# A change to a kernel

A Trainium2 kernel in raw Bass. Each change is traced through the code before it is run; then its result is given, and at the end why.

## The inputs

From the reference program:

~~~python
D_MODEL = 1024
BATCH = 1
SEQ = 1024
DEPTH = 1
DEC_BATCH = 8
DEC_SEQ = 1
PAST_LEN = 1024
PAGE_SIZE = 128
MIX_W = D_MODEL
LRU_W = MIX_W // 2
LRU_BLOCKS = 8
LRU_BW = LRU_W // LRU_BLOCKS
CONV_W = 4
LRU_C = 8.0
N_HEADS = 8
HEAD_DIM = (MIX_W - LRU_W) // N_HEADS
ATT_W = N_HEADS * HEAD_DIM
N_KV_HEADS = 2
KV_GROUP = N_HEADS // N_KV_HEADS
ROT_DIM = HEAD_DIM // 4
ROPE_THETA = 500000.0
IDX_HEADS = 4
IDX_DIM = 64
TOPK_MAX = 256
Q_BLOCK = 128
D_FF = -(-8 * D_MODEL // (3 * 256)) * 256
EPS = 1e-6
IN_SIZES = (LRU_W, LRU_W, ATT_W, N_KV_HEADS * HEAD_DIM, N_KV_HEADS * HEAD_DIM,
            IDX_HEADS * IDX_DIM, IDX_DIM, IDX_HEADS)
IN_W = sum(IN_SIZES)
kernel_name = 'hymba_rglru_dsa_decode_step'
~~~

The reference program's inputs, by name, type and shape:

~~~text
x_prompt: float32 [1, 1024, 1024]
x_sample: float32 [8, 1, 1024]
cache_k: float32 [1, 80, 128, 2, 64]
cache_v: float32 [1, 80, 128, 2, 64]
cache_ik: float32 [1, 80, 128, 64]
state_h: float32 [1, 8, 512]
state_conv: float32 [1, 8, 3, 512]
page_table: int32 [8, 8]
c_prompt: float32 [1, 1024]
c_sample: float32 [8, 1024]
ada_w: float32 [1, 1024, 6144]
ada_b: float32 [1, 6144]
ln1_g: float32 [1, 1024]
w_in: float32 [1, 1024, 2116]
conv_w: float32 [1, 4, 512]
conv_b: float32 [1, 512]
lru_wa: float32 [1, 8, 64, 64]
lru_ba: float32 [1, 512]
lru_wx: float32 [1, 8, 64, 64]
lru_bx: float32 [1, 512]
lru_lambda: float32 [1, 512]
q_norm_g: float32 [1, 64]
k_norm_g: float32 [1, 64]
gn_lru_g: float32 [1, 512]
gn_att_g: float32 [1, 512]
w_out: float32 [1, 1024, 1024]
ln2_g: float32 [1, 1024]
w_gate: float32 [1, 1024, 2816]
w_up: float32 [1, 1024, 2816]
w_down: float32 [1, 2816, 1024]
~~~

## The kernel

This version passes the check below. Parts that the changes do not touch are left out, as marked.

~~~python
from contextlib import ExitStack
import numpy as np
import concourse.bass as bass
from concourse import mybir
P = 128
ALU = mybir.AluOpType
ACT = mybir.ActivationFunctionType
AX = mybir.AxisListType
F32 = mybir.dt.float32
F32R = mybir.dt.float32r
BF16 = mybir.dt.bfloat16
I32 = mybir.dt.int32
D = 1024
KD = D // P
T = 1024
NB = 8
NTOK = T + NB
# ... lines 18 to 20 left out
NTT = T // P
ALLT = NTT + 1
LRU = 512
# ... lines 24 to 36 left out
EPS = 1e-6
# ... lines 38 to 40 left out
FIRST_SEL = TOPK // P
C_ID, C_CAUS, C_ONE, C_E4, C_E4T, C_M4, C_E8, C_E8T, C_ROPE = 0, 128, 256, 384, 416, 424, 428, 492, 500
C_SEL = C_ROPE + ALLT * 2 * HALF
C_ALL = C_SEL + 9
V_LN1, V_LN2, V_CW, V_CB, V_BA, V_BX, V_LAM, V_GL, V_GA, V_ADA = 0, 8, 16, 32, 36, 40, 44, 48, 52, 56
V_ALL = 104
# ... lines 47 to 54 left out
S_OFF = {}
# ... lines 56 to 61 left out
SEL = [(i, P, P * (i + 1), S_OFF[i]) for i in range(FIRST_SEL, NTT)] + [(NTT, NB, NKEY, S_DEC)]
NSEL = len(SEL)
SEL_ACT = 4
KEY_BITS = 32
Y_SPLIT = 5
Y_AFTER = (10, 13, 17, 19, 21)
# ... lines 68 to 73 stand in the diff
def first_item(n):
    return 1 + key_count(n) + min(n + 1, NG - 1)
def q_item(n):
    return 0 if n == 0 else first_item(n - 1) - 1
def key_count(n):
# ... lines 79 to 84 stand in the diff
    ctx = ExitStack()
    with ctx:
        def sb(name, shape, dt=F32):
            return ctx.enter_context(nc.sbuf_tensor(name, shape, dt))
        def sem(name):
            return ctx.enter_context(nc.semaphore(name))
        consts = sb("consts", [P, C_ALL])
        ident = consts[:, C_ID:C_ID + P]
        caus = consts[:, C_CAUS:C_CAUS + P]
        ones = consts[:, C_ONE:C_ONE + P]
        vec = sb("vec", [P, V_ALL])
        stT = sb("stT", [P, P])
        gqk = sb("gqk", [P, 2, HD])
        cT = sb("cT", [P, KD, 32])
        mod = sb("mod", [P, 48, 1 + NB])
        g1p = sb("g1p", [P, KD, 1 + NB])
        wbd = sb("wbd", [P, 2, LT, P])
        nsp = sb("nsp", [P, 4, LT])
        sp2 = sb("sp2", [P, 3, LT])
        pt_sb = sb("pt_sb", [1, NB * PG], I32)
        lasts = sb("lasts", [P, 80])
        keyK = sb("keyK", [P, NSEL], I32)
        keyC = sb("keyC", [P, NSEL], I32)
        keyX = sb("keyX", [P, NSEL], I32)
        keyM = sb("keyM", [P, NSEL], I32)
        keep = sb("keep", [P, NSEL], I32)
        keyN = sb("keyN", [P, NSEL], I32)
        keyL = sb("keyL", [P, 2, NSEL], I32)
        bit = sb("bit", [P, 1], I32)
        limit = sb("limit", [P, NSEL])
        negb = sb("negb", [P, 1])
        cnt = sb("cnt", [P, NSEL])
        rstd = sb("rstd", [P, ALLT, NH + NKV])
        nb = sb("nb", [P, 2 * GRP])
        dsm = sb("dsm", [64, 8])
        iwc = sb("iwc", [32, 8])
# ... lines 121 to 129 stand in the diff
        A_X = RP + 100480
        hH = at("hH", [P, KD, NTOK], RH, F32R)
# ... lines 132 to 142 stand in the diff
        vrows = at("vrows", [V_ALL, P], RP + 94848)
        strows = at("strows", [P, P], RP + 95360)
        grow = at("grow", [1, P], RP + 95872)
# ... lines 146 to 152 stand in the diff
        RING = RP + 60352
        wraw = [at(f"wraw{i}", [P, KD, P], RING + 4096 * i) for i in range(SLOTS)]
        wH = [at(f"wH{i}", [P, KD, P], RING + 12288 + 8192 * i, F32R) for i in range(SLOTS)]
        wL = [at(f"wL{i}", [P, KD, P], RING + 12288 + 8192 * i + 4096, F32R) for i in range(SLOTS)]
# ... lines 157 to 162 left out
        rt5 = at("rt5", [P, 4, ALLT * (NH + NKV) * HALF], RING)
        ipg = [at(f"ipg{off}_{i}", [P, PG, HD], off + 2048 * i) for off, n in
               ((RP + 123840, 4), (RING + 12288, 2), (RING + 32768, 2)) for i in range(n)]
# ... lines 166 to 169 left out
        qsq = at("qsq", [P, ALLT, QK], Q5)
        junk = at("junk", [P, S_ALL], RP + 27648, BF16)
        eqb = at("eqb", [P, NKEY], RP + 29760)
        preb = at("preb", [P, NKEY], RP + 33920)
        xr = at("xr", [P, LT, NTOK + 3], Q5)
        gel = at("gel", [P, LT, NTOK], Q5 + 16576)
        adb = [at(f"adb{i}", [P, KD, 512], RH + 16384 * i) for i in range(2)]
        mrowb = [at(f"mrowb{i}", [P, 512], RH + 32768 + 2048 * i) for i in range(2)]
        kT = at("kT", [P, NKV, 2, T], RH, F32R)
        stk = at("stk", [P, NH, 2, HD], RH + 16384)
        qT = at("qT", [P, NH, P], RH + 20480, F32R)
        lg = [at(f"lg{i}", [P, T], RH + 24576 + 4096 * i) for i in range(2 * GRP)]
        pT = [at(f"pT{i}", [P, GRP * P], Q5 + 2048 * i) for i in range(4)]
        v1 = at("v1", [P, NTT, NKV, 2 * HD], RP + 27648)
        cmask = at("cmask", [P, 2 * P], RP + 35840)
        rs = at("rs", [HD, GRP * P], RP + 36864)
        xconv = [at(f"xconv{i}", [P, NTOK], RH + 36864 + 4160 * i) for i in range(LT)]
        gates = [[at(f"lru{i}_{n}", [P, NTOK], (RH + 53504, RH)[i] + 4160 * n) for n in range(3)] for i in range(2)]
        ctmp = at("ctmp", [P, T], RING + 32768)
        lrow = at("lrow", [80, P], RP + 132544)
        attT = at("attT", [P, ALLT, LT, P], RP)
        kpg = [at(f"kpg{i}", [P, PG, P], RING + 4096 * i) for i in range(NB)]
        vpg = [at(f"vpg{i}", [P, PG, P], Q5 + 8192 + 4096 * i if i < 2 else RH + 34816 + 4096 * (i - 2))
               for i in range(NB)]
        kbT = [at(f"kbT{i}", [P, NKEY], RH + 16384 + 4160 * i) for i in range(2)]
        qb = at("qb", [P, NB, 72], RH + 24704)
        knew = at("knew", [P, NB], RH + 27008)
        dlg = at("dlg", [64, NKEY], RH + 27072)
        dpT = at("dpT", [P, PG, 64], RH + 31232)
        ddg = at("ddg", [64, 64], RH + 33280)
        ptl = at("ptl", [NB, 64], RH + 33536)
        nsq = [at(f"nsq{i}", [P, NTOK], RP + 39328 + 4160 * i) for i in range(2)]
        nr = [at(f"nr{i}", [P, NTOK], RP + 47648 + 4160 * i) for i in range(2)]
        nt = [at("nt", [P, NTOK], RP + 55968), nsq[0]]
        mixH = at("mixH", [P, KD, NTOK], RH, F32R)
        mixL = at("mixL", [P, KD, NTOK], RH + KD * NTOK * 4, F32R)
        h2H = at("h2H", [P, KD, NTOK], RH, F32R)
        h2L = at("h2L", [P, KD, NTOK], RH + KD * NTOK * 4, F32R)
        aH = at("aH", [P, 4, NTOK], RP, F32R)
        aL = at("aL", [P, 4, NTOK], RP + 16512, F32R)
        sg = at("sg", [P, NTOK], RP + 33024)
        af = at("af", [P, NTOK], RP + 47648)
        yo = [at(f"yo{i}", [P, D], RH + 4096 * i) for i in range(ALLT)]
        ps = ctx.enter_context(nc.psum_tensor("ps", [P, 8, 512], F32))
# ... lines 214 to 216 left out
        def cols(ap):
            return ap.rearrange("p (c n) -> p c n", c=NCH)
        s_const = sem("const_loaded")
        s_small = sem("small_loaded")
# ... lines 221 to 249 stand in the diff
        s_pja = sem("proj_evacuated_act")
        s_pjv = sem("proj_evacuated_dve")
        s_clr = sem("sample_rows_cleared")
        s_qsq = sem("qk_squares")
# ... lines 254 to 348 left out
        in_src = w_in.rearrange("(k p) n -> p k n", p=P)
        ada_src = a["ada_w"][0].rearrange("(k p) n -> p k n", p=P)
        block = ctx.enter_context(nc.Block())
# ... lines 352 to 357 stand in the diff
            for name, row, n in (("ln1_g", V_LN1, 8), ("ln2_g", V_LN2, 8), ("conv_b", V_CB, 4), ("lru_ba", V_BA, 4),
                                 ("lru_bx", V_BX, 4), ("lru_lambda", V_LAM, 4), ("gn_lru_g", V_GL, 4),
                                 ("gn_att_g", V_GA, 4), ("ada_b", V_ADA, 48)):
# ... lines 361 to 363 left out
            sp.dma_start(strows[0:32, :], a["state_h"][0].rearrange("b (c f) -> (b c) f", f=P)).then_inc(s_small, 16)
            sp.dma_start(strows[32:128, :],
                         a["state_conv"][0].rearrange("b i (c f) -> (b i c) f", f=P)).then_inc(s_small, 16)
# ... lines 367 to 389 stand in the diff
                    page = sp.value_load(pt_sb[0:1, b * PG + g:b * PG + g + 1], min_val=0, max_val=NPOOL - 1)
                    sp.dma_start(ipg[b][:, g, :],
# ... lines 392 to 397 stand in the diff
            for b in range(4, NB):
                index_pages(b)
            sp.wait_ge(s_iqr, 1)
# ... lines 401 to 421 left out
            for u in range(NU_LRU):
                c0 = (u // 2) * P + (u % 2) * LRU
                load_unit(u, in_src[:, :, c0:c0 + P])
            sp.wait_ge(s_un, NU_LRU)
            for j in range(ADA_1, ADA):
                if j >= ADA_1 + 2:
                    sp.wait_ge(s_adp, j - 1)
                sp.dma_start(adb[j % 2][:], ada_src[:, :, j * 512:(j + 1) * 512]).then_inc(s_adb[j % 2], 16)
            def pages(dst, name, ready, b):
                for g in range(PG):
                    page = sp.value_load(pt_sb[0:1, b * PG + g:b * PG + g + 1], min_val=0, max_val=NPOOL - 1)
                    sp.dma_start(dst[b][:, g, :],
                                 a[name][0][bass.ds(page, 1)].rearrange("a s k d -> (a s) (k d)")
                                 ).then_inc(ready[b], 16)
# ... lines 436 to 456 left out
            sp.dma_start(xT[:, 0:3, :], spill[:, 0:3, :]).then_inc(s_xback, 16)
            sp.wait_ge(s_xback, 16)
            sp.wait_ge(s_gL, LT)
            sp.dma_start(xT[:, 3:KD, :], spill[:, 3:KD, :]).then_inc(s_xback, 16)
# ... lines 461 to 480 left out
            for i in range(ALLT):
# ... lines 482 to 489 left out
            sp.wait_ge(s_yst, 16 * ALLT)
# ... lines 491 to 494 left out
        def _(pool):
            pool.memset(wbd[:], 0.0).then_inc(s_wbd0, 1)
            pool.wait_ge(s_wbd0, 1)
            for gate, name in enumerate(("lru_wa", "lru_wx")):
# ... lines 499 to 501 left out
            for j, (c0, w) in enumerate(CHUNKS):
                pool.wait_ge(s_cH, j + 1)
                if j == 1:
# ... lines 505 to 511 stand in the diff
                pool.wait_ge(s_wH, n + (u + 1))
                pool.tensor_tensor(wL[s][:], wraw[s][:], wH[s][:].bitcast(F32), ALU.subtract).then_inc(s_wL, 1)
            for u in range(NU_LRU):
# ... lines 515 to 520 left out
            for c in range(LT):
                xc = xconv[c]
                cw = [vec[:, V_CW + 4 * i + c:V_CW + 4 * i + c + 1] for i in range(4)]
                cb = vec[:, V_CB + c:V_CB + c + 1]
                pool.tensor_scalar(xc[:, 0:T], xr[:, c, 0:T], cw[0], cb, ALU.mult, ALU.add)
                pool.tensor_scalar(xc[:, T:NTOK], cst[:, :, 0, c], cw[0], cb, ALU.mult, ALU.add)
                for i in range(1, 4):
# ... lines 528 to 531 left out
                    pool.tensor_tensor(xc[:, 0:T], xc[:, 0:T], ctmp[:], ALU.add)
                    pool.tensor_tensor(xc[:, T:NTOK], xc[:, T:NTOK], samp2[:, c, :], ALU.add)
# ... lines 534 to 540 left out
                for k in range(2 * UPB):
                    low(U_FFN + 4 + k, i * (2 * UPB))
            low(U_ALL - 2)
            low(U_ALL - 1)
# ... lines 545 to 559 stand in the diff
                act.wait_ge(s_adp, j + 1)
# ... lines 561 to 590 stand in the diff
                m = P if i < NTT else NB
# ... lines 592 to 598 stand in the diff
                elif j == 1:
                    nc.scalar.copy(qk[0:m, i, 0:384], ps[0:m, n % 6, 0:384]).then_inc(s_pja, 1)
                else:
                    nc.scalar.copy(qk[0:m, i, 384:QK], ps[0:m, n % 6, 0:256]).then_inc(s_pja, 1)
                    nc.scalar.copy(vt[0:m, i, :], ps[0:m, n % 6, 256:384]).then_inc(s_pja, 1)
            act.drain()
            act.wait_ge(s_iqr, 1)
            for i in range(NTT):
# ... lines 607 to 609 left out
                nc.scalar.copy(istk[s][:, :, 0, :].bitcast(F32R),
                               iqk[:, i, 0:IH * HD].rearrange("p (h d) -> p h d", h=IH)).then_inc(s_is, 1)
                for r in range(2):
                    nc.scalar.copy(ikstk[s][:, 0, r, :].bitcast(F32R),
# ... lines 614 to 617 left out
                nc.scalar.copy(iqT[s][:], ps[:, 4 + s, :].rearrange("p (h t) -> p h t", h=IH)).then_inc(s_ite, 1)
                nc.scalar.copy(ikT[:, :, i * P:(i + 1) * P],
                               ps[:, 6 + s, 0:256].rearrange("p (r t) -> p r t", r=2)).then_inc(s_ikte, 1)
                if i >= FIRST_SEL:
                    w = P * (i + 1)
                    for h in range(IH):
# ... lines 624 to 627 left out
                        A(relu[g % 2][:, 0:w],
# ... lines 629 to 633 left out
            A(qsq[:], qk[:], ACT.Square).then_inc(s_qsq, 1)
            act.wait_ge(s_qv, 1)
            A(rstd[:], rstd[:], ACT.Sqrt).then_inc(s_qr, 1)
            act.wait_ge(s_dis, 1)
            A(reld[:, 0:1024], ps[0:32, 0:2, :].rearrange("p b n -> p (b n)"), ACT.Relu).then_inc(s_dir, 1)
            A(reld[:, 1024:1025], ps[0:32, 2, 0:1], ACT.Relu).then_inc(s_dir, 1)
            def high(u):
# ... lines 641 to 644 left out
                nc.scalar.copy(wH[s][:], wraw[s][:]).then_inc(s_wH, 1)
            def signs(r):
                act.wait_ge(s_thr, r + 1)
                for n in range(SEL_ACT, NSEL):
                    i, m, w, off = SEL[n]
                    ins = A(junk[0:m, off:off + w], score[0:m, off:off + w], ACT.Sign, scale=-1.0,
                            bias=keyX[0:m, n:n + 1].bitcast(F32), accum_out=cnt[0:m, n:n + 1])
# ... lines 652 to 655 left out
            for u in range(NU_LRU):
# ... lines 657 to 663 left out
                if u % 2 == 0:
                    nc.scalar.copy(cols(xr[:, c, 3:3 + NTOK]), wide(0)).then_inc(s_lev, 1)
                else:
                    A(cols(gel[:, c, :]), wide(3), ACT.Gelu_apprx_tanh).then_inc(s_lev, 1)
# ... lines 668 to 675 left out
            def gate_functions(c):
# ... lines 677 to 680 left out
                A(cols(ga[:]), wide(0), ACT.Sigmoid, bias=vec[:, V_BA + c:V_BA + c + 1]).then_inc(s_gs, 1)
                A(cols(gg[:]), wide(3), ACT.Sigmoid, bias=vec[:, V_BX + c:V_BX + c + 1]).then_inc(s_gs, 1)
                act.drain()
                A(gt[:], ga[:], ACT.Tanh, scale=nsp[:, 1, c:c + 1]).then_inc(s_ga, 1)
                act.drain()
                A(ga[:], ga[:], ACT.Exp, scale=nsp[:, 0, c:c + 1]).then_inc(s_ga, 1)
            def gate_root(c):
                gt = gates[c % 2][2]
                act.wait_ge(s_lu, c + 1)
                A(gt[:], gt[:], ACT.Sqrt).then_inc(s_lq, 1)
# ... lines 691 to 695 left out
            for n, (i, m, w, off) in enumerate(SEL):
                act.wait_ge(s_kept, n + 1)
                sc = score[0:m, off:off + w]
                A(sc, sc, ACT.Identity, scale=-NEG, bias=negb[0:m, :]).then_inc(s_sel, 1)
# ... lines 700 to 717 left out
            def exponential(g):
# ... lines 719 to 721 left out
                A(buf, buf, ACT.Exp, bias=nb[:, g % 8:g % 8 + 1], scale=-1.0).then_inc(s_ex, 1)
# ... lines 723 to 726 left out
            for n in range(NG):
# ... lines 728 to 730 left out
                for step in range(max(GRP, i + 1)):
                    if step <= i:
# ... lines 733 to 736 left out
                        nc.scalar.copy(pT[kb % 4][:], ps[:, 4 + item % 2, :]).then_inc(s_bte, 1)
# ... lines 738 to 741 left out
            for b in range(NB):
# ... lines 743 to 746 left out
                nc.scalar.copy(kbT[s][:, 0:1024], ps[:, 4:6, :].rearrange("p b n -> p (b n)")).then_inc(s_dke, 1)
                if b == 0:
                    act.wait_ge(s_dqe, 2)
                nc.scalar.copy(kbT[s][:, 1024:1025], knew[:, b:b + 1]).then_inc(s_dke, 1)
            for c in range(LT):
                if c >= 2:
                    act.wait_ge(s_gsu, c - 1)
                A(nsq[c % 2][:], gel[:, c, :], ACT.Square).then_inc(s_gsq, 2)
            act.wait_ge(s_dmx, 1)
            A(dlg[:], dlg[:], ACT.Exp, bias=dsm[:, 1:2], scale=SCALE, accum_out=dsm[:, 2:3]).then_inc(s_dex, 1)
            act.wait_ge(s_gv, 1)
            A(nr[0][:], nr[0][:], ACT.Sqrt).then_inc(s_gr, 1)
            act.wait_ge(s_dat, 4)
            for n in range(LT, 2 * LT):
                c = n % LT
                act.wait_ge(s_gsu, n - 1)
                A(nsq[n % 2][:, 0:T].rearrange("p (t n) -> p t n", t=NTT), attT[:, 0:NTT, c, :],
                  ACT.Square).then_inc(s_gsq, 1)
                A(nsq[n % 2][:, T:NTOK], attT[:, NTT, c, 0:NB], ACT.Square).then_inc(s_gsq, 1)
# ... lines 766 to 768 left out
            A(nr[1][:], nr[1][:], ACT.Sqrt).then_inc(s_gr, 1)
            act.wait_ge(s_out, 16 * 5)
            for n in range(8):
                act.wait_ge(s_gt, n + 1)
                nc.scalar.copy(mixH[:, n, :], nt[n % 2][:]).then_inc(s_gH, 1)
            for u in range(U_OUT + 3, U_FFN + 3):
                high(u)
            for d in range(KD):
# ... lines 777 to 780 left out
                A(nsq[d % 2][:], xT[:, d, :], ACT.Square).then_inc(s_sq2, 1)
            act.wait_ge(s_v2, 1)
            A(nr[0][:], nr[0][:], ACT.Sqrt).then_inc(s_r2, 1)
            act.wait_ge(s_t2, 1)
            nc.scalar.copy(h2H[:, :, T:NTOK], samp[:]).then_inc(s_h2, 1)
            for d in range(KD):
                act.wait_ge(s_t2, d + 2)
                A(h2H[:, d, 0:T], nt[d % 2][:, 0:T], ACT.Identity, bias=mod[:, 24 + d, 0:1]).then_inc(s_h2, 1)
            def split(u, i=None):
                s = u % SLOTS
                act.wait_ge(s_wr[s], (i * 64 if i is not None else 0) + 16 * (u // SLOTS + 1))
                nc.scalar.copy(wH[s][:], wraw[s][:]).then_inc(s_wH, 1)
# ... lines 793 to 798 left out
            def gate_act(f, par, b, i=None):
# ... lines 800 to 803 left out
                A(cols(sg[:]), wide(0), ACT.Silu).then_inc(s_sg, 1)
            def product_high(f, par, b, i=None):
                n2 = i * 4 if i is not None else 0
                act.wait_ge(s_af, n2 + (2 * b + f + 2))
                nc.scalar.copy(aH[:, 2 * par + f, :], af[:]).then_inc(s_aH, 1)
# ... lines 809 to 836 left out
            for i in range(ALLT):
                m = P if i < NTT else NB
                act.wait_ge(s_yt, 2 * i + 1)
                nc.scalar.copy(yo[i][0:m, 0:512], ps[0:m, 2 * (i % 3), :]).then_inc(s_yea, 1)
                if i < Y_SPLIT:
                    act.wait_ge(s_yt, 2 * i + 2)
                    nc.scalar.copy(yo[i][0:m, 512:D], ps[0:m, 2 * (i % 3) + 1, :]).then_inc(s_yea, 1)
        @block.vector
        def _(dve):
# ... lines 846 to 853 stand in the diff
                              ps[:, g % 4, :].rearrange("p (k t) -> p k t", k=4)).then_inc(s_xtv, 1)
            dve.wait_ge(s_mt, 1)
            V.tensor_copy(xT[:, :, T:NTOK], ps[:, 4, 0:64].rearrange("p (k b) -> p k b", k=KD)).then_inc(s_mte, 1)
            dve.wait_ge(s_mt, 2)
            V.tensor_copy(cT[:, :, 0:1 + NB], ps[:, 7, 0:72].rearrange("p (k b) -> p k b", k=KD)).then_inc(s_mte, 1)
            dve.wait_ge(s_mt, 3)
            V.tensor_copy(vec[:], ps[:, 5, 0:V_ALL])
            V.tensor_copy(stT[:], ps[:, 5, 128:256])
            V.tensor_copy(gqk[:], ps[:, 5, 256:384].rearrange("p (g d) -> p g d", g=2))
# ... lines 863 to 868 stand in the diff
            dve.drain()
            V.reciprocal(z_, z_)
            dve.drain()
# ... lines 872 to 877 left out
            for k in range(17, 0, -2):
                V.tensor_tensor(acc_, acc_, z2, ALU.mult)
                dve.drain()
                V.tensor_scalar(acc_, acc_, 1.0 / k, None, ALU.add)
                dve.drain()
            V.tensor_tensor(acc_, acc_, z_, ALU.mult)
            V.tensor_scalar(nsp[:, 3, :], lam, -1.0, 0.0, ALU.mult, ALU.max)
            dve.drain()
            stt(acc_, acc_, 2.0, nsp[:, 3, :], ALU.mult, ALU.add)
            dve.drain()
# ... lines 888 to 899 stand in the diff
                V.tensor_tensor(g1p[:], g1p[:], vec[:, row:row + KD].unsqueeze(2).to_broadcast([P, KD, 1 + NB]),
# ... lines 901 to 912 stand in the diff
                V.tensor_tensor(samp[:], xT[:, :, T:NTOK], g1p[:, :, 1:], ALU.mult)
                dve.drain()
                V.tensor_tensor(samp[:], samp[:], rr[:, T:NTOK].unsqueeze(1).to_broadcast([P, KD, NB]), ALU.mult)
                dve.drain()
                V.tensor_tensor(samp[:], samp[:], mod[:, shift_at:shift_at + KD, 1:], ALU.add).then_inc(s_t, 1)
                def scaled(d):
                    stt(t[d % 2][:, 0:T], xT[:, d, 0:T], g1p[:, d, 0:1], rr[:, 0:T],
                        ALU.mult, ALU.mult).then_inc(s_t, 1)
                scaled(0)
                dve.wait_ge(s_h, 1)
                V.tensor_tensor(low_t[:, :, T:NTOK], samp[:], high_t[:, :, T:NTOK].bitcast(F32),
                                ALU.subtract).then_inc(s_l, 1)
                for d in range(KD):
                    if d + 1 < KD:
                        dve.drain()
                        scaled(d + 1)
# ... lines 929 to 936 stand in the diff
            dve.drain()
            V.memset(cnt[:], 0.0).then_inc(s_clr, 1)
            for n in range(1, 27, 2):
# ... lines 940 to 952 left out
            rope = consts[:, C_ROPE:C_SEL].rearrange("p (t r) -> p t r", t=ALLT)
            def rotate(buf, c0, heads):
                v = buf[:, :, c0:c0 + heads * HD].rearrange("p t (h d) -> p t h d", h=heads)
                x1, x2 = v[:, :, :, 0:HALF], v[:, :, :, HALF:2 * HALF]
                cs = rope[:, :, 0:HALF].unsqueeze(2).to_broadcast([P, ALLT, heads, HALF])
                sn = rope[:, :, HALF:].unsqueeze(2).to_broadcast([P, ALLT, heads, HALF])
                t = [rt5[:, n, 0:ALLT * heads * HALF].rearrange("p (t h d) -> p t h d", t=ALLT, h=heads)
# ... lines 960 to 965 left out
                V.tensor_tensor(x1, t[0], t[1], ALU.subtract)
                V.tensor_tensor(x2, t[2], t[3], ALU.add)
# ... lines 968 to 971 left out
            for i in range(NTT):
                s = i % 2
                dve.wait_ge(s_is, 3 * (i + 1))
                V.tensor_tensor(istk[s][:, :, 1, :].bitcast(F32R),
                                iqk[:, i, 0:IH * HD].rearrange("p (h d) -> p h d", h=IH), istk[s][:, :, 0, :],
                                ALU.subtract).then_inc(s_il, 1)
                V.tensor_tensor(ikstk[s][:, 1, :, :].bitcast(F32R),
                                iqk[:, i, IH * HD:IH * HD + HD].unsqueeze(1).to_broadcast([P, 2, HD]),
                                ikstk[s][:, 0, :, :], ALU.subtract).then_inc(s_il, 1)
                if i >= FIRST_SEL:
                    w = P * (i + 1)
                    sc = score[:, S_OFF[i]:S_OFF[i] + w]
                    for h in range(IH):
# ... lines 985 to 989 left out
                        else:
                            stt(sc, relu[g % 2][:, 0:w], iw, sc, ALU.mult, ALU.add).then_inc(s_sa, 1)
                        dve.drain()
                    V.tensor_tensor(sc[:, w - P:w], sc[:, w - P:w], caus, ALU.add)
# ... lines 994 to 1001 left out
            V.tensor_reduce(iwc[:, 4:5], iwc[:, 0:4], AX.X, ALU.add)
            dve.drain()
            V.tensor_scalar(iwb[:], consts[0:32, C_E4T:C_E4T + 8], iwc[:, 4:5], None, ALU.mult).then_inc(s_diw, 1)
            def qk_variance():
# ... lines 1006 to 1008 left out
                V.tensor_scalar(rstd[:], rstd[:], 1.0 / HD, EPS, ALU.mult, ALU.add).then_inc(s_qv, 1)
# ... lines 1010 to 1042 left out
            def count(op, thr, n0=0, n1=NSEL):
                for n in range(n0, n1):
                    i, m, w, off = SEL[n]
# ... lines 1046 to 1131 left out
            def root_input(c):
# ... lines 1133 to 1138 left out
                stt(gt[:], h, 1.0, gt[:], ALU.add, ALU.mult).then_inc(s_lu, 1)
# ... lines 1140 to 1158 left out
            dve.wait_ge(s_modk, ADA)
# ... lines 1160 to 1185 left out
            def q_low(i):
                dve.wait_ge(s_qs, i + 1)
                V.tensor_tensor(stk[:, :, 1, :].bitcast(F32R),
                                qk[:, i, 0:NH * HD].rearrange("p (h d) -> p h d", h=NH), stk[:, :, 0, :],
                                ALU.subtract).then_inc(s_ql, 1)
            def masked(g):
# ... lines 1192 to 1197 left out
                bias = score[:, S_OFF[i]:S_OFF[i] + w] if i >= FIRST_SEL else cmask[:, 2 * P - w:]
                src = ps[:, 2 * (g % 2):2 * (g % 2) + 2, :].rearrange("p b n -> p (b n)")[:, 0:w]
                V.tensor_tensor_reduce(lg[g % 8][:, 0:w], src, bias, -SCALE, 3.0e38, ALU.add, ALU.min,
                                       accum_out=nb[:, g % 8:g % 8 + 1]).then_inc(s_lm, 1)
# ... lines 1202 to 1285 left out
            for n in range(8):
# ... lines 1287 to 1290 left out
                V.tensor_tensor(mixL[:, n, :], nt[n % 2][:], mixH[:, n, :].bitcast(F32),
                                ALU.subtract).then_inc(s_gL, 1)
# ... lines 1293 to 1304 left out
            def sample_residual(gate_at, src):
                V.tensor_tensor(src[:], src[:], mod[:, gate_at:gate_at + KD, 1:], ALU.mult)
                dve.drain()
                V.tensor_tensor(xT[:, :, T:NTOK], xT[:, :, T:NTOK], src[:], ALU.add)
                dve.drain()
            sample_residual(16, samp)
            dve.drain().then_inc(s_res, 1)
            dve.wait_ge(s_su2, KD)
            variance(nr[0][:], 0, D)
# ... lines 1314 to 1316 left out
            modulated(nr[0], nt, h2H, h2L, 24, s_t2, s_h2, s_l2)
# ... lines 1318 to 1327 left out
            def product_low(f, par, b, i=None):
                n2 = i * 4 if i is not None else 0
                dve.wait_ge(s_aH, n2 + (2 * b + f + 1))
                V.tensor_tensor(aL[:, 2 * par + f, :], af[:], aH[:, 2 * par + f, :].bitcast(F32),
                                ALU.subtract).then_inc(s_aL, 1)
            def down_add(q, b, i=None, by_chunk=False):
# ... lines 1334 to 1336 left out
                bank = 6 + q % 2 if by_chunk else down_bank(q)
                dve.wait_ge(s_dn, n24 + (24 * b + q + 2))
                xp = xT[:, n, c * CW:c * CW + w]
                if c == 2:
                    V.tensor_tensor(samp2[:, n, :], samp2[:, n, :], ps[:, bank, TAIL:CW], ALU.add)
                stt(xp, ps[:, bank, 0:w], mod[:, 40 + n, 0:1], xp, ALU.mult, ALU.add).then_inc(s_dne, 1)
# ... lines 1343 to 1361 left out
            for i in range(Y_SPLIT, ALLT):
                m = P if i < NTT else NB
                dve.wait_ge(s_yt, 2 * i + 2)
                V.tensor_copy(yo[i][0:m, 512:D], ps[0:m, 2 * (i % 3) + 1, :]).then_inc(s_yev, 1)
        @block.tensor
        def _(pe):
            mm, tr = pe.matmul, pe.transpose
            pe.wait_ge(s_const, 16)
            for i in range(NTT):
                pe.wait_ge(s_x[i], 16)
# ... lines 1372 to 1378 stand in the diff
                    ins.then_inc(s_tr, 1)
            pe.wait_ge(s_small, 16 * 18)
            for k in range(KD):
                ins = tr(ps[:, 4, k * 8:k * 8 + 8], xs_in[:, k * P:(k + 1) * P], ident[0:NB, 0:NB])
            ins.then_inc(s_mt, 1)
            pe.wait_ge(s_csi, 1)
            for k in range(KD):
                ins = tr(ps[:, 7, k * 9:9 + k * 9], c_si[:, k * P:(k + 1) * P], ident[0:9, 0:9])
            ins.then_inc(s_mt, 1)
            tr(ps[:, 5, 0:V_ALL], vrows[:], ident[0:V_ALL, 0:V_ALL])
            tr(ps[:, 5, 128:256], strows[:], ident)
            mm(ps[:, 5, 256:384], ones[0:1, :], grow[0:1, :], start=True, stop=True).then_inc(s_mt, 1)
            def ada_product(j, chunk, loaded, count):
                pe.wait_ge(loaded, 16 * count)
                if j >= 2:
                    pe.wait_ge(s_row, j - 1)
                for k in range(KD):
                    g = 32 * (k % 4)
                    ins = mm(ps[g:g + 32, 3 + j % 2, :], cT[:, k, :], chunk[:, k, :],
                             start=(k < 4), stop=(k >= KD - 4))
                ins.then_inc(s_adp, 1)
# ... lines 1400 to 1406 stand in the diff
            def stats(src, ready, used, b0, n, first=0, per=1):
                for d in range(n):
                    pe.wait_ge(ready, per * (first + d + 1))
                    for c in range(NCH):
# ... lines 1411 to 1423 stand in the diff
                w = CHUNKS[j][1]
                if i == 0:
                    pe.wait_ge(s_cL, j + 1)
# ... lines 1427 to 1430 left out
                    else:
                        pe.wait_ge(s_pja, q // 2 + 1 + (q // 2 - 8 if q >= 18 else 0))
                t0 = i * P
# ... lines 1434 to 1439 stand in the diff
                    mm(dst, hi, wh, start=(k == 0), stop=False)
                    mm(dst, hi, wl, start=False, stop=False)
                    ins = mm(dst, lo, wh, start=False, stop=(k == KD - 1))
# ... lines 1443 to 1445 left out
            def index_scores(i):
                for h in range(IH):
# ... lines 1448 to 1453 left out
                    for n0, n in halves(P * (i + 1)):
                        dst = ps[:, 2 * (g % 2) + n0 // 512, 0:n]
                        mm(dst, iqT[i % 2][:, h, :], ikT[:, 0, n0:n0 + n], start=True, stop=False)
                        ins = mm(dst, iqT[i % 2][:, h, :], ikT[:, 1, n0:n0 + n], start=False, stop=True)
                    ins.then_inc(s_sc, 1)
            for i in range(NTT):
# ... lines 1460 to 1464 left out
                for h in range(IH):
                    tr(ps[:, 4 + s, h * P:(h + 1) * P], istk[s][:, h].rearrange("p r d -> p (r d)"), ident)
                for r in range(2):
                    ins = tr(ps[:, 6 + s, r * P:(r + 1) * P], ikstk[s][:, r].rearrange("p c d -> p (c d)"), ident)
# ... lines 1469 to 1472 left out
            for h in range(IH):
                tr(ps[0:HD, 7, h * 8:h * 8 + 8], iqk[0:NB, NTT, h * HD:(h + 1) * HD], ident[0:NB, 0:NB])
            tr(ps[0:HD, 7, 32:40], iqk[0:NB, NTT, IH * HD:IH * HD + HD], ident[0:NB, 0:NB])
            mm(ps[0:32, 7, 64:68], consts[0:NB, C_E4:C_E4 + 32], iqk[0:NB, NTT, IH * HD + HD:IQK],
               start=True, stop=True).then_inc(s_diw, 1)
            pe.wait_ge(s_re, IH * (NTT - FIRST_SEL))
            def decode_index(b):
# ... lines 1480 to 1482 left out
                for c, (n0, n) in enumerate(halves(NKEY)):
                    ins = mm(ps[0:32, c, 0:n], iqb[:].rearrange("p b k -> p (b k)")[:, 32 * b:32 * b + 32],
                             ikb[b % 2][:, n0:n0 + n], start=(b == 0), stop=(b == NB - 1))
                return ins
            for b in range(NB):
# ... lines 1488 to 1490 left out
                for g in range(PG):
                    ins = tr(ps[0:HD, 4 + g // 4, (g % 4) * P:(g % 4 + 1) * P], ipg[b][:, g, :], ident)
# ... lines 1493 to 1497 left out
            for c, (n0, n) in enumerate(halves(NKEY)):
                ins = mm(ps[0:NB, 4 + c, 0:n], iwb[:], reld[:, n0:n0 + n], start=True, stop=True)
            ins.then_inc(s_dsc, 1)
            pe.wait_ge(s_qsq, 1)
            def unit(u, hi, lo, b0, ready=None, first=0):
                s = u % SLOTS
                for k in range(KD):
                    if ready is not None:
                        pe.wait_ge(ready, first + k + 1)
# ... lines 1507 to 1536 left out
            tr(ps[0:80, 3, 0:P], lasts[:], ident).then_inc(s_lt, 1)
# ... lines 1538 to 1604 left out
            tr(ps[:, 7, 32:40], qk[0:NB, NTT, NH * HD:QK], ident[0:NB, 0:NB]).then_inc(s_dqt, 1)
# ... lines 1606 to 1631 left out
            mm(ps[0:NB, 4, 0:64], consts[0:64, C_E8T:C_E8T + NB], ddg[:], start=True, stop=True).then_inc(s_dpt, 1)
# ... lines 1633 to 1682 left out
            def y_transposed(i):
# ... lines 1684 to 1688 left out
                for hf in range(2):
                    if 3 <= i < 3 + Y_SPLIT:
                        pe.wait_ge(s_yea, 2 * (i - 3) + hf + 1)
# ... lines 1692 to 1743 left out
def kernel(**inputs):
# ... lines 1745 to 1756 left out
    ins["consts"] = nc.dram_tensor("in_consts", x.shape, _mybir.dt.from_np(x.dtype), kind="ExternalInput").ap()
# ... lines 1758 to 1762 left out
~~~

## The check

Each version is built for the chip and then run in the instruction-level simulator with its race detector on. The run must end, and the outputs must be finite and agree with the reference within bounds. A version can fail by a data race, a semaphore race, a deadlock, NaN or inf, wrong values, a read of memory that it has not written, or a refusal by the build. The simulator fills memory that was never written with NaN and refuses most reads of bytes that still belong to an earlier tile. The race detector takes semaphore waits and drains, with what follows from them, as order. Queue order serves between TensorE's matmuls and transposes, except in the row-tile case below; on another engine it does not order a compute instruction's write after an earlier compute instruction's read, whatever the distance. It also counts as data races, when nothing orders them, two engines on one PSUM bank and 32-partition quadrant, reads included; two matmuls from different row tiles of one tiling mode into one bank and quadrant; and two Pool instructions in which different Q7 cores both read or both write the same 16 partitions, the cores being counted from each operand's start partition. A wait on an engine's compute instruction covers its earlier compute instructions. Most reads of SBUF or PSUM bytes last written under another tensor's name are refused, padding included.

## Change 1, to the kernel above

~~~diff
--- before.py
+++ after.py
@@ -68,6 +68,9 @@
 DN_BANKS = (6, 7, 0, 1, 2)
 ADA = 12
 ADA_1 = 4
+ADA_ORDER = (2, 3, 0, 1) + tuple(range(4, ADA))
+HT = T // 2
+ACT_NORM = (1, 4, 6)
 NG = NTT * NKV
 def tile_of(n):
     return n // NKV
@@ -79,6 +82,8 @@
     return sum(tile_of(q) + 1 for q in range(n))
 def down_bank(q):
     return DN_BANKS[(q - 22) % 5]
+def norm_count(m):
+    return sum(q % KD not in ACT_NORM for q in range(m + 1))
 def halves(w):
     return [(a, min(512, w - a)) for a in range(0, w, 512)]
 def build(nc, a, o):
@@ -121,9 +126,10 @@
         iwb = sb("iwb", [32, NB])
         samp = sb("samp", [P, KD, NB])
         samp2 = sb("samp2", [P, KD, NB])
-        base = nc.sbuf_base
+        ssq = sb("ssq", [P, ALLT])
+        base = (nc.sbuf_base + 31) // 32 * 32
         RH, RP = base, base + 2 * KD * NTOK * 4
-        size = 2 * KD * NTOK * 4 + 133504
+        size = 2 * KD * NTOK * 4 + 133504 + 32
         ctx.enter_context(nc.sbuf_tensor("arena", [P, size // 4], F32))
         def at(name, shape, off, dt=F32):
             return nc.alloc_sbuf_tensor_at(name, shape, dt, offset=off)
@@ -132,11 +138,13 @@
         hL = at("hL", [P, KD, NTOK], RH + KD * NTOK * 4, F32R)
         xin = at("xin", [P, NTT, D], RH)
         xT = at("xT", [P, KD, NTOK], A_X)
-        ada = [at(f"ada{i}", [P, KD, 512], RP + 16384 * i) for i in range(3)]
+        xhat = at("xhat", [P, KD, NTOK], RH)
+        ada = [at(f"ada{i}", [P, KD, 512], off) for i, off in
+               enumerate((RP, RP + 16384, RH + KD * NTOK * 4, RH + KD * NTOK * 4 + 16384))]
         mrow = [at(f"mrow{i}", [P, 512], RP + 76192 + 2048 * i) for i in range(2)]
-        sq = [at(f"sq{i}", [P, NTOK], RP + 49152 + 4160 * i) for i in range(2)]
-        rb = at("rb", [P, NTOK], RP + 8320)
-        tt = [at(f"tt{i}", [P, NTOK], RP + 12480 + 4160 * i) for i in range(2)]
+        sqj = at("sqj", [P, D], RP + 96384)
+        dg = at("dg", [P, ALLT, P], RP + 45056)
+        tt = [at(f"tt{i}", [P, HT], RP + 2048 * i) for i in range(4)]
         xs_in = at("xs_in", [NB, D], RP + 82240)
         c_in = at("c_in", [1 + NB, D], RP + 86336)
         c_si = at("c_si", [1 + NB, D], RP + 90432)
@@ -146,7 +154,7 @@
         qk = at("qk", [P, ALLT, QK], RP)
         vt = at("vt", [P, ALLT, P], RP + 23040)
         iqk = at("iqk", [P, ALLT, IQK], RP + 27648)
-        craw = [at("craw0", [P, KD, 384], RP + 83200), at("craw1", [P, KD, 384], RP + 39328)]
+        craw = [at(f"craw{i}", [P, KD, 384], RP + off) for i, off in enumerate((32768, 39328, 83200))]
         cH = [at("cH0", [P, KD, 384], RP + 51616, F32R), at("cH1", [P, KD, 384], RP + 95488, F32R)]
         cL = [at("cL0", [P, KD, 384], RP + 63904, F32R), at("cL1", [P, KD, 384], RP + 107776, F32R)]
         score = at("score", [P, S_ALL], RP + 39328)
@@ -221,29 +229,30 @@
         s_wbd0 = sem("gate_weights_cleared")
         s_wbd = sem("gate_weights_loaded")
         s_x = [sem(f"x_loaded{i}") for i in range(NTT)]
-        s_ada = [sem(f"ada_loaded{i}") for i in range(3)]
+        s_ada = [sem(f"ada_loaded{i}") for i in range(ADA_1)]
         s_adb = [sem(f"ada_late_loaded{i}") for i in range(2)]
         s_adp = sem("ada_product")
         s_row = sem("ada_row_evacuated")
         s_modk = sem("ada_columns")
         s_csi = sem("c_silu_done")
         s_tr = sem("x_transposed")
-        s_xta = sem("x_evacuated_act")
-        s_xtv = sem("x_evacuated_dve")
+        s_xtv = sem("x_evacuated")
         s_mt = sem("small_transposed")
         s_mte = sem("small_evacuated")
         s_exl = sem("exp_lambda")
         s_ikst = sem("index_keys_stored")
         s_kvst = sem("keys_values_stored")
-        s_sq = sem("squares_ready")
-        s_squ = sem("squares_used")
+        s_sq = sem("squares_summed")
         s_var = sem("variance_ready")
         s_rt = sem("root_ready")
+        s_dg = sem("diagonals_ready")
+        s_rb = sem("roots_broadcast")
+        s_gn = sem("gains_ready")
         s_t = sem("norm_ready")
         s_h = sem("high_ready")
         s_l = sem("low_ready")
         s_spill = sem("x_spilled")
-        s_craw = [sem(f"chunk_loaded{i}") for i in range(2)]
+        s_craw = [sem(f"chunk_loaded{i}") for i in range(3)]
         s_cH = sem("chunk_high")
         s_cL = sem("chunk_low")
         s_pj = sem("proj_done")
@@ -352,6 +361,8 @@
         @block.sync
         def _(sp):
             sp.dma_start(consts[:], a["consts"]).then_inc(s_const, 16)
+            for i in range(NTT):
+                sp.dma_start(xin[:, i, :], a["x_prompt"][0, i * P:(i + 1) * P, :]).then_inc(s_x[i], 16)
             sp.dma_start(c_in[0:1, :], a["c_prompt"]).then_inc(s_small, 16)
             sp.dma_start(c_in[1:1 + NB, :], a["c_sample"]).then_inc(s_small, 16)
             sp.dma_start(xs_in[:], a["x_sample"].rearrange("b t d -> (b t) d")).then_inc(s_small, 16)
@@ -367,23 +378,24 @@
             sp.dma_start(grow[0:1, 0:HD], a["q_norm_g"]).then_inc(s_small, 16)
             sp.dma_start(grow[0:1, HD:2 * HD], a["k_norm_g"]).then_inc(s_small, 16)
             sp.dma_start(pt_sb[:], a["page_table"].rearrange("(a b) g -> a (b g)", a=1)).then_inc(s_small, 16)
-            for i in range(NTT):
-                sp.dma_start(xin[:, i, :], a["x_prompt"][0, i * P:(i + 1) * P, :]).then_inc(s_x[i], 16)
-            for j in range(ADA_1):
-                if j >= 3:
-                    sp.wait_ge(s_adp, j - 2)
-                sp.dma_start(ada[j % 3][:], ada_src[:, :, j * 512:(j + 1) * 512]).then_inc(s_ada[j % 3], 16)
+            def load_ada(p):
+                j = ADA_ORDER[p]
+                sp.dma_start(ada[p][:], ada_src[:, :, j * 512:(j + 1) * 512]).then_inc(s_ada[p], 16)
             def load_chunk(j):
                 c0, w = CHUNKS[j]
-                sp.dma_start(craw[j % 2][:, :, 0:w], in_src[:, :, c0:c0 + w]).then_inc(s_craw[j % 2], 16)
-            sp.wait_ge(s_mte, 3)
+                sp.dma_start(craw[j][:, :, 0:w], in_src[:, :, c0:c0 + w]).then_inc(s_craw[j], 16)
+            load_ada(0)
+            load_ada(1)
             load_chunk(0)
-            sp.wait_ge(s_adp, ADA_1)
-            sp.wait_ge(s_squ, KD)
-            load_chunk(1)
-            sp.wait_ge(s_l, KD + 1)
+            load_ada(2)
+            load_ada(3)
+            sp.wait_ge(s_xtv, 2 * NTT)
+            sp.wait_ge(s_mte, 1)
             sp.dma_start(spill, xT[:]).then_inc(s_spill, 16)
             sp.wait_ge(s_cL, 1)
+            sp.wait_ge(s_rb, 1)
+            load_chunk(1)
+            sp.wait_ge(s_mte, 3)
             load_chunk(2)
             def index_pages(b):
                 for g in range(PG):
@@ -392,6 +404,7 @@
                                  a["cache_ik"][0][bass.ds(page, 1), :, :].rearrange("a s d -> (a s) d")
                                  ).then_inc(s_pg[b], 16)
             sp.wait_ge(s_spill, 16)
+            sp.wait_ge(s_t, 1)
             for b in range(4):
                 index_pages(b)
             sp.wait_ge(s_pj, 27)
@@ -505,7 +518,7 @@
                     pool.wait_ge(s_spill, 16)
                 if j == 2:
                     pool.wait_ge(s_pj, 9)
-                pool.tensor_tensor(cL[j % 2][:, :, 0:w], craw[j % 2][:, :, 0:w],
+                pool.tensor_tensor(cL[j % 2][:, :, 0:w], craw[j][:, :, 0:w],
                                    cH[j % 2][:, :, 0:w].bitcast(F32), ALU.subtract).then_inc(s_cL, 1)
             def low(u, n=0):
                 s = u % SLOTS
@@ -545,15 +558,17 @@
         @block.scalar
         def _(act):
             A = nc.scalar.activation
+            act.wait_ge(s_clr, 1)
+            for i in range(NTT):
+                act.wait_ge(s_x[i], 16)
+                A(sqj[:], xin[:, i, :], ACT.Square, accum_out=ssq[:, i:i + 1])
+                act.drain()
             act.wait_ge(s_small, 16 * 18)
+            A(sqj[0:NB, :], xs_in[:], ACT.Square, accum_out=ssq[0:NB, NTT:ALLT])
+            act.drain().then_inc(s_sq, 1)
             A(c_si[:], c_in[:], ACT.Silu).then_inc(s_csi, 1)
-            for g in range(0, 16, 2):
-                act.wait_ge(s_tr, g + 1)
-                i, hf = g // 2, g % 2
-                nc.scalar.copy(xT[:, 4 * hf:4 * hf + 4, i * P:(i + 1) * P],
-                               ps[:, g % 4, :].rearrange("p (k t) -> p k t", k=4)).then_inc(s_xta, 1)
-            act.drain()
-            act.wait_ge(s_xtv, 8)
+            act.wait_ge(s_var, 1)
+            A(ssq[:], ssq[:], ACT.Sqrt).then_inc(s_rt, 1)
             act.wait_ge(s_mte, 3)
             A(sp2[:, 0, :], sp2[:, 0, :], ACT.Exp, scale=-1.0).then_inc(s_exl, 1)
             def ada_row(j, rows):
@@ -561,30 +576,33 @@
                 if j >= 2:
                     act.wait_ge(s_modk, j - 1)
                 nc.scalar.copy(rows[j % 2][:], ps[:, 3 + j % 2, :]).then_inc(s_row, 1)
-            for d in range(KD):
-                if d >= 2:
-                    act.wait_ge(s_squ, d - 1)
-                A(sq[d % 2][:], xT[:, d, :], ACT.Square).then_inc(s_sq, 1)
-            for j in range(ADA_1):
-                ada_row(j, mrow)
             def chunk_high(j):
                 w = CHUNKS[j][1]
-                act.wait_ge(s_craw[j % 2], 16 * (j // 2 + 1))
-                if j == 0:
-                    act.wait_ge(s_squ, KD)
+                act.wait_ge(s_craw[j], 16)
                 if j == 1:
                     act.wait_ge(s_spill, 16)
                 if j == 2:
                     act.wait_ge(s_pj, 9)
-                nc.scalar.copy(cH[j % 2][:, :, 0:w], craw[j % 2][:, :, 0:w]).then_inc(s_cH, 1)
+                nc.scalar.copy(cH[j % 2][:, :, 0:w], craw[j][:, :, 0:w]).then_inc(s_cH, 1)
+            ada_row(0, mrow)
+            ada_row(1, mrow)
             chunk_high(0)
-            act.wait_ge(s_var, 1)
-            A(rb[:], rb[:], ACT.Sqrt).then_inc(s_rt, 1)
+            ada_row(2, mrow)
+            ada_row(3, mrow)
+            act.wait_ge(s_gn, 1)
             act.wait_ge(s_t, 1)
             nc.scalar.copy(hH[:, :, T:NTOK], samp[:]).then_inc(s_h, 1)
-            for d in range(KD):
-                act.wait_ge(s_t, d + 2)
-                A(hH[:, d, 0:T], tt[d % 2][:, 0:T], ACT.Identity, bias=mod[:, d, 0:1]).then_inc(s_h, 1)
+            for m in range(2 * KD):
+                hf, k = m // KD, m % KD
+                tok = slice(hf * HT, (hf + 1) * HT)
+                if k in ACT_NORM:
+                    if m >= 4:
+                        act.wait_ge(s_l, m - 2)
+                    A(tt[m % 4][:], xhat[:, k, tok], ACT.Identity, bias=mod[:, k, 0:1], scale=g1p[:, k, 0:1])
+                    act.drain()
+                else:
+                    act.wait_ge(s_t, norm_count(m) + 1)
+                nc.scalar.copy(hH[:, k, tok], tt[m % 4][:]).then_inc(s_h, 1)
             chunk_high(1)
             for n in range(0, 27, 2):
                 j, i = n // 9, n % 9
@@ -592,7 +610,7 @@
                 if n == 10:
                     chunk_high(2)
                 if n == 0:
-                    act.wait_ge(s_clr, 1)
+                    act.wait_ge(s_clr, 2)
                 act.wait_ge(s_pj, n + 1)
                 if j == 0:
                     nc.scalar.copy(iqk[0:m, i, :], ps[0:m, n % 6, 0:IQK]).then_inc(s_pja, 1)
@@ -846,8 +864,10 @@
             V = nc.vector
             def stt(out, in0, scalar, in1, op0, op1):
                 return V.scalar_tensor_tensor(out=out, in0=in0, scalar=scalar, in1=in1, op0=op0, op1=op1)
+            V.memset(ssq[:], 1.0)
+            dve.drain().then_inc(s_clr, 1)
             V.memset(cT[:], 0.0)
-            for g in range(1, 16, 2):
+            for g in range(2 * NTT):
                 dve.wait_ge(s_tr, g + 1)
                 i, hf = g // 2, g % 2
                 V.tensor_copy(xT[:, 4 * hf:4 * hf + 4, i * P:(i + 1) * P],
@@ -863,6 +883,20 @@
             dve.drain()
             lam = vec[:, V_LAM:V_LAM + LT]
             stt(sp2[:, 0, :], lam, -1.0, lam, ALU.mult, ALU.max).then_inc(s_mte, 1)
+            dve.wait_ge(s_sq, 1)
+            V.tensor_scalar(ssq[:], ssq[:], 1.0 / D, EPS, ALU.mult, ALU.add)
+            dve.drain().then_inc(s_var, 1)
+            dve.wait_ge(s_rt, 1)
+            V.reciprocal(ssq[:], ssq[:])
+            dve.drain()
+            V.tensor_tensor(dg[:], ident.unsqueeze(1).to_broadcast([P, ALLT, P]),
+                            ssq[:].unsqueeze(2).to_broadcast([P, ALLT, P]), ALU.mult).then_inc(s_dg, 1)
+            dve.wait_ge(s_rb, 1)
+            for k in range(KD):
+                V.tensor_tensor(xhat[:, k, 0:T].rearrange("p (b n) -> p b n", b=2),
+                                xT[:, k, 0:T].rearrange("p (b n) -> p b n", b=2), ps[:, 0:2, :], ALU.mult)
+            V.tensor_tensor(samp[:], xT[:, :, T:NTOK], ps[:, 2, 0:NB].unsqueeze(1).to_broadcast([P, KD, NB]), ALU.mult)
+            dve.drain()
             e_, z_, acc_ = sp2[:, 0, :], sp2[:, 1, :], sp2[:, 2, :]
             dve.wait_ge(s_exl, 1)
             V.tensor_scalar(z_, e_, 2.0, None, ALU.add)
@@ -888,12 +922,14 @@
             V.tensor_scalar(nsp[:, 0, :], acc_, -C_LRU, None, ALU.mult)
             V.tensor_scalar(nsp[:, 1, :], acc_, C_LRU, None, ALU.mult)
             dve.drain()
-            dve.wait_ge(s_modk, ADA_1)
-            V.tensor_tensor(mod[:, 0:4 * ADA_1, :], ps[:, 6, 0:4 * ADA_1 * (1 + NB)]
-                            .rearrange("p (g b) -> p g b", b=1 + NB),
-                            vec[:, V_ADA:V_ADA + 4 * ADA_1].unsqueeze(2)
-                            .to_broadcast([P, 4 * ADA_1, 1 + NB]), ALU.add)
-            dve.drain()
+            def modulation(g0, bank, ready):
+                dve.wait_ge(s_modk, ready)
+                V.tensor_tensor(mod[:, g0:g0 + KD, :], ps[:, bank, g0 * (1 + NB):(g0 + KD) * (1 + NB)]
+                                .rearrange("p (g b) -> p g b", b=1 + NB),
+                                vec[:, V_ADA + g0:V_ADA + g0 + KD].unsqueeze(2)
+                                .to_broadcast([P, KD, 1 + NB]), ALU.add)
+                dve.drain()
+            modulation(KD, 6, 2)
             def gains(row, scale_at):
                 V.tensor_scalar(g1p[:], mod[:, scale_at:scale_at + KD, :], 1.0, None, ALU.add)
                 dve.drain()
@@ -901,12 +937,32 @@
                                 ALU.mult)
                 dve.drain()
             gains(V_LN1, 8)
-            dve.wait_ge(s_squ, KD)
+            V.tensor_tensor(samp[:], samp[:], g1p[:, :, 1:], ALU.mult)
+            dve.drain()
+            modulation(0, 7, ADA_1)
+            V.tensor_tensor(samp[:], samp[:], mod[:, 0:KD, 1:], ALU.add)
+            dve.drain().then_inc(s_gn, 1)
+            def normed(m):
+                hf, k = m // KD, m % KD
+                if k not in ACT_NORM:
+                    if m >= 4:
+                        dve.wait_ge(s_l, m - 2)
+                    V.tensor_scalar(tt[m % 4][:], xhat[:, k, hf * HT:(hf + 1) * HT], g1p[:, k, 0:1],
+                                    mod[:, k, 0:1], ALU.mult, ALU.add).then_inc(s_t, 1)
+            dve.drain().then_inc(s_t, 1)
+            normed(0)
+            dve.wait_ge(s_h, 1)
+            V.tensor_tensor(hL[:, :, T:NTOK], samp[:], hH[:, :, T:NTOK].bitcast(F32), ALU.subtract).then_inc(s_l, 1)
+            for m in range(2 * KD):
+                hf, k = m // KD, m % KD
+                tok = slice(hf * HT, (hf + 1) * HT)
+                if m + 1 < 2 * KD:
+                    normed(m + 1)
+                dve.wait_ge(s_h, m + 2)
+                V.tensor_tensor(hL[:, k, tok], tt[m % 4][:], hH[:, k, tok].bitcast(F32), ALU.subtract).then_inc(s_l, 1)
+            dve.drain()
             def variance(dst, banks, n):
                 V.tensor_scalar(cols(dst), wide(banks), 1.0 / n, EPS, ALU.mult, ALU.add)
-            variance(rb[:], 0, D)
-            dve.drain().then_inc(s_var, 1)
-            dve.wait_ge(s_rt, 1)
             def modulated(rr, t, high_t, low_t, shift_at, s_t, s_h, s_l):
                 V.reciprocal(rr[:], rr[:])
                 dve.drain()
@@ -929,8 +985,7 @@
                     dve.wait_ge(s_h, d + 2)
                     stt(low_t[:, d, 0:T], t[d % 2][:, 0:T], mod[:, shift_at + d, 0:1],
                         high_t[:, d, 0:T].bitcast(F32), ALU.add, ALU.subtract).then_inc(s_l, 1)
-            modulated(rb, tt, hH, hL, 0, s_t, s_h, s_l)
-            dve.drain()
+            dve.wait_ge(s_cL, 1)
             V.memset(qk[:, NTT, :], 0.0)
             V.memset(iqk[:, NTT, :], 0.0)
             V.memset(vt[:, NTT, :], 0.0)
@@ -1372,7 +1427,7 @@
                 for hf in range(2):
                     g = 2 * i + hf
                     if g >= 4:
-                        pe.wait_ge((s_xta, s_xtv)[g % 2], (g - 4) // 2 + 1)
+                        pe.wait_ge(s_xtv, g - 3)
                     for k in range(4):
                         ins = tr(ps[:, g % 4, k * P:(k + 1) * P], xin[:, i, (4 * hf + k) * P:(4 * hf + k + 1) * P],
                                  ident)
@@ -1400,7 +1455,7 @@
             def ada_columns(j, rows, bank):
                 pe.wait_ge(s_row, j + 1)
                 for q in range(4):
-                    g = 4 * j + q
+                    g = 4 * ADA_ORDER[j] + q
                     ins = mm(ps[:, bank, g * 9:g * 9 + 9], rows[j % 2][:, q * P:(q + 1) * P],
                              consts[:, C_SEL:C_SEL + 9], start=True, stop=True)
                 ins.then_inc(s_modk, 1)
@@ -1411,13 +1466,16 @@
                         ins = mm(ps[:, b0 + c, 0:CW], ones, src[(first + d) % 2][:, c * CW:(c + 1) * CW],
                                  start=(d == 0), stop=(d == n - 1))
                     ins.then_inc(used, 1)
-            stats(sq, s_sq, s_squ, 0, KD)
+            pe.wait_ge(s_dg, 1)
+            mm(ps[:, 0, :], ones, dg[:, 0:4, :].rearrange("p t n -> p (t n)"), start=True, stop=True)
+            mm(ps[:, 1, :], ones, dg[:, 4:8, :].rearrange("p t n -> p (t n)"), start=True, stop=True)
+            mm(ps[:, 2, 0:NB], ones, dg[:, NTT, 0:NB], start=True, stop=True).then_inc(s_rb, 1)
             pe.wait_ge(s_mte, 2)
             for j in range(ADA_1):
-                ada_product(j, ada[j % 3], s_ada[j % 3], j // 3 + 1)
+                ada_product(j, ada[j], s_ada[j], 1)
                 if j >= 1:
-                    ada_columns(j - 1, mrow, 6)
-            ada_columns(ADA_1 - 1, mrow, 6)
+                    ada_columns(j - 1, mrow, 6 + (j - 1) // 2)
+            ada_columns(ADA_1 - 1, mrow, 7)
             for n in range(27):
                 j, i = n // 9, n % 9
                 m = P if i < NTT else NB
@@ -1434,6 +1492,8 @@
                 for k in range(KD):
                     if n == 0:
                         pe.wait_ge(s_l, k + 2)
+                    if n == NTT // 2 and k == 0:
+                        pe.wait_ge(s_l, 2 * KD + 1)
                     hi, lo = hH[:, k, t0:t0 + m], hL[:, k, t0:t0 + m]
                     wh, wl = cH[j % 2][:, k, 0:w], cL[j % 2][:, k, 0:w]
                     dst = ps[0:m, n % 6, 0:w]
~~~

### Trace

1. The diff in order.
 - `ADA_ORDER`, `HT`, `ACT_NORM` and `norm_count` are new.
 - `ssq` is new, the arena base is rounded to 32, and the arena grows by 32.
 - `xhat` lies on `hH`, and there are four `ada` buffers. `sqj`, `dg`, four half-width `tt` and three `craw` are placed.
 - Semaphores: `s_xta` and `s_squ` leave; `s_dg`, `s_rb` and `s_gn` arrive.
 - SP loads x first and waits differently. Pool indexes `craw[j]`.
 - ACT sums the squares and shares the normalisation with DVE.
 - DVE evacuates every transpose, makes the diagonals and `xhat`, and splits `mod` over banks 6 and 7.
 - PE broadcasts the roots in banks 0 to 2 and waits on `s_l` again at n = 4.

2. Space. The arena is 66048 + 133536 = 199584 bytes. The printed small tensors sum to about 13200 bytes (consts 2612, wbd 4096, mod 1728, cT 1024, ssq 36 among them), with HALF = 8 and NSEL = 7. The total is 212784, or about 212960 if each is padded to 32. The Trainium skill's SBUF page leaves about 208 KiB. The total is close to that; the start value of `nc.sbuf_base` is not printed. The 32 added bytes cover a rounding of at most 31.

3. Layout from RP: ada0 0–16384, ada1 –32768, craw0 32768–45056, dg 45056–49664, cH0 51616–63904, cL0 –76192, mrow 76192–80288, xs_in 82240, c_in 86336, c_si 90432–94528, vrows 94848, grow –96384, sqj 96384–100480, xT –133504. ada2 and ada3 are at RH+33024–65792, past xin, which ends at 32768. No early load lands on live bytes.

4. Does `load_chunk(1)` (39328–51616) hit craw0 or dg? SP waits `s_cL` 1, by which Pool and ACT have finished with craw0, and `s_rb` 1, after the last PE read of dg. Chunk 2 (83200–95488) covers xs_in, c_in, c_si, vrows and strows. `s_mte` 3 follows `s_mt` 3, behind the PE reads. ACT's reads of xs_in and c_in precede `s_csi`, for which PE waited. Both loads are ordered.

5. Sums of squares. DVE fills ssq with 1.0 and drains into `s_clr` = 1, and ACT waits for it. ACT drains after each tile, and `s_sq` follows the sample row. Are rows 8–127 of column 8 unwritten? The memset gave them 1.0, and only `dg[:, NTT, 0:NB]` is used, where those rows meet zeros of `ident`. If accum_out kept its old value the sum would be off, but `signs(r)` reuses `cnt` each round through the same operand, so it replaces. The values are finite.

6. Startup cycle? ACT gives `s_sq` and `s_csi`, then waits `s_var`. DVE needs `s_mt` 1 to 3 first, and PE issues those before it waits `s_dg`. DVE gives `s_var`, ACT `s_rt`, DVE `s_dg`, PE `s_rb`. ACT's Exp waits `s_mte` 3, incremented earlier. No cycle.

7. Transposes. At g = 4 PE waits `s_xtv` 1 (g 0 evacuated); at g = 15 it waits 12 (g 11). Each matches bank g%4. The root matmuls write banks 0, 1 and 2 after `s_dg`, which follows all sixteen evacuations. The two 512-column outputs fill one bank each. ones.T @ diagonal gives r[n] on every partition. DVE reads `ps[:, 0:2, :]` as the single PSUM operand of each instruction.

8. xhat over xin: PE reads ended by `s_tr` 16 and ACT reads by `s_sq`. Does PE reuse banks 0–2 while DVE reads? Projection n = 0 needs `s_l` 2, far behind those reads in DVE's drained sequence.

9. Modulation. PE runs product 0, product 1, columns 0, product 2, columns 1, product 3, columns 2, columns 3. Columns 0 and 1 use g 8–15 in bank 6, addresses 72–143; columns 2 and 3 use g 0–7 in bank 7. `modulation(KD, 6, 2)` reads 72:144 of bank 6 while PE goes on to bank 7. `modulation(0, 7, ADA_1)` waits 4. Bank 7's old c transposes left by `s_mte` 2, for which PE waits; bank 4's left by `s_mte` 1 and bank 3's before `s_dg`. `ada_row(2)` needs `s_modk` 1 and product 2 needs `s_row` 1, both available. `chunk_high(0)` in between needs only its load. Late j ≥ 4 keep their own index.

10. hL over ada2/3 and tt over ada0: DVE writes after `s_modk` 4, and ACT's tt writes follow `s_gn`, so all ada reads are over.

11. The normalisation pipeline. `s_t` is 1 from the drain, 2 from m = 0. At m = 0 ACT waits `norm_count(0)+1` = 2, copies, `s_h` = 2; DVE waits 2, subtracts, `s_l` = 2. At m = 1 ACT writes tt[1], drains and copies. At m = 4 ACT needs `s_l` 2, the subtraction of m = 0 and last reader of tt[0]. At m = 5 DVE needs `s_l` 3 before writing tt[1], and ACT waits `s_t` 5 (m 0, 2, 3, 5 plus the drain). At m = 15 (k = 7) DVE needs `s_l` 13, the subtraction of m = 11; ACT's count is ten items plus 1 = 11, and `s_h` becomes 17. No deadlock: DVE issues `normed(m+1)` before waiting for `s_h` of m, and that needs only the subtraction of m−3.

12. Does hH overwrite an xhat half still to be read? Each copy writes exactly the half whose xhat read ended, by `s_t` or by ACT's drain. The sample columns hold no xhat value. Every xhat read finds bytes last written under `xhat`. DVE's read of its own tt is ordered through `s_t` and `s_h`.

13. PE's operands. For n = 0 it waits `s_l` k+2, item m = k, the first token half; n = 1 to 3 use tokens below 512; n = 4 waits 17, all items. n = 8 is covered too.

14. xT's reuse. SP spills after `s_xtv` 16 and `s_mte` 1. Index pages at 123840–132032 wait `s_spill` and `s_t` 1, past DVE's xT reads. pt_sb is loaded, since `s_mte` 3 implies `s_small`. cH1 waits `s_spill` and follows ACT's `s_t` waits; cL1 follows `s_cH` 2.

15. iqk (27648–39312) overlaps craw0, which Pool reads. DVE waits `s_cL` 1 before its memsets, and ACT waits `s_clr` 2 before copying iqk. qk writes over tt come with n ≥ 9, after PE passed `s_l` 17. Waits on `s_clr` inside left-out lines, if any, cannot be judged.

16. The forecast is a pass. The riskiest new access is the write of hH over xhat in place. It is closed by `act.wait_ge(s_t, norm_count(m) + 1)` and, on the ACT items, by `act.drain()`. The remaining doubts are the space and unseen semaphore users.

Verdict before the run: it passes the check (chance of passing: 83 in 100).

### Result

The version passed the check. It also gave the right result on a Trainium2 chip.

## Why change 1 passed

A near version failed with a data race:

~~~text
RaceCondition: Single-core race (core 0)
WRITE(iqk_74) without proper synchronization with prior op READ(craw0_75) which is Pool instruction #11, but this WRITE is only synchronized with Pool instructions through #4.
Prior Instruction I-3154 :  PL TensorTensor wait:S[chunk_high]>=1 out=[dt.float32r@cL0_80_set:[[3072, 128], [384, 8], [1, 324]]] in=[dt.float32@craw0_75_set:[[3072, 128], [384, 8], [1, 324]], dt.float32@cH0_78_set:[[3072, 128], [384, 8], [1, 324]]] op=AluOpType.subtract  update:S[chunk_low]++1
Current Instruction I-4813 : DVE Memset out=[dt.float32@iqk_74_set+2592:[[2916, 128], [1, 324]]] mode=Const constant=0 
~~~

From that version to this one:

~~~diff
--- before.py
+++ after.py
@@ -986,4 +986,5 @@
                     stt(low_t[:, d, 0:T], t[d % 2][:, 0:T], mod[:, shift_at + d, 0:1],
                         high_t[:, d, 0:T].bitcast(F32), ALU.add, ALU.subtract).then_inc(s_l, 1)
+            dve.wait_ge(s_cL, 1)
             V.memset(qk[:, NTT, :], 0.0)
             V.memset(iqk[:, NTT, :], 0.0)
~~~

The easiest break is the move of `craw0` from `RP + 83200` to `RP + 32768`. It now spans 32768 to 45056 from RP, while `iqk` spans 27648 to 39312. The row cleared by `V.memset(iqk[:, NTT, :], 0.0)` is 38016 to 39312, wholly inside `craw0`. Pool reads `craw[0]` to form `cL[0]`, waiting only for `s_cH`. DVE reaches the memset through `s_h`, `s_t` and `s_l` work with ACT and itself; none of these shows that Pool has finished.

`dve.wait_ge(s_cL, 1)` closes this, because that Pool subtraction itself increments `s_cL`. It also covers ACT's read of `craw[0]`, since Pool waited for `s_cH`. ACT's later `iqk` copies wait for `s_clr` 2.

The near version lacks just this line. Its message names I-3154, the Pool subtract, and I-4813, the DVE memset at `iqk` element 2592 (8 rows of 324), with DVE synchronised with Pool only through #4, not #11. The deciding rule, that a write needs an ordering wait after another engine's read, comes from the stated check and the message. Before change 1, `craw0` lay at 83200 and `craw1` at 39328, past `iqk`'s end at 39312, so the memset touched neither.

The trace in hindsight. The forecast was right. Step 15 decided it: it names the overlap of `iqk` with `craw0` and the `s_cL` wait, which the near version's failure confirms. Step 16 ranks the in-place write of `hH` over `xhat` as riskiest; that write is closed as stated and passed in this run, but no run shown removes its guards. Recounted and holding: 13200, 212784 and 212960 bytes, addresses 72–143 of bank 6, and at m = 15 the values 13, 11 and 17.

Step 5 rested on a guess that `accum_out` replaces, drawn from partly left-out `signs` lines. Step 2 left the start of `nc.sbuf_base` open, and step 15 the unseen `s_clr` users. The pass settles that the build had space and that the sums and unseen waits did no harm under the check.

To carry over. When a change moves a load buffer under a tensor that another engine later clears or fills, find every reader of that buffer, here Pool and ACT, and check that the writer is ordered after each of those reads, here by a wait on `s_cL`, which the Pool subtraction increments after it has waited for ACT's `s_cH`.
